# A change to a kernel

A Trainium2 kernel in raw Bass. Each change is traced through the code before it is run; then its result is given, and at the end why.

## The inputs

From the reference program:

~~~python
D_MODEL = 1024
BATCH = 1
SEQ = 256
DEPTH = 2
N_EVEN = (DEPTH + 1) // 2
N_ODD = DEPTH // 2
RMS_EPS = 1e-6
GDN_HEADS = 4
GDN_DK = 128
GDN_DV = 128
GDN_CONV = 4
GDN_CHUNK = 64
GDN_QK = GDN_HEADS * GDN_DK
GDN_VD = GDN_HEADS * GDN_DV
GDN_SPLITS = (GDN_QK, GDN_QK, GDN_VD, GDN_VD, GDN_HEADS, GDN_HEADS)
GDN_COLS = sum(GDN_SPLITS)
RWKV_HEADS = 8
RWKV_HEAD = 64
RWKV_DIM = RWKV_HEADS * RWKV_HEAD
DECAY_LORA = 32
AAA_LORA = 32
MV_LORA = 32
GATE_LORA = 96
RWKV_LN_EPS = 64e-5
RWKV_SPLITS = (RWKV_DIM, RWKV_DIM, RWKV_DIM, DECAY_LORA, AAA_LORA, GATE_LORA)
RWKV_COLS = sum(RWKV_SPLITS)
EV_COLS = GDN_COLS + RWKV_COLS
MIX_WIDTH_EVEN = GDN_VD + RWKV_DIM
DIL_PATTERNS = ((128, 1), (512, 4), (2048, 16))
N_DIL_GROUPS = len(DIL_PATTERNS)
DIL_HEADS = 8
DIL_HEAD_DIM = 64
DIL_WIDTH = DIL_HEADS * DIL_HEAD_DIM
DIL_QKV = N_DIL_GROUPS * DIL_WIDTH
OD_COLS = 3 * DIL_QKV
ATT_BLOCK = 128
ROPE_THETA = 10000.0
N_GROUPS = 4
EXPERTS_PER_GROUP = 4
EXPERT_FF = 256
~~~

The reference program's inputs, by name, type and shape:

~~~text
x: float32 [1, 256, 1024]
positions: int32 [1, 256]
ev_norm: float32 [1, 1024]
ev_w_in: float32 [1, 1024, 3752]
rwkv_vres_down: float32 [0, 1024, 32]
ev_w_out: float32 [1, 1024, 1024]
gdn_conv_w: float32 [1, 4, 1536]
gdn_A_log: float32 [1, 4]
gdn_dt_bias: float32 [1, 4]
gdn_norm: float32 [1, 128]
rwkv_mu: float32 [1, 1696]
rwkv_w0: float32 [1, 512]
rwkv_w2: float32 [1, 32, 512]
rwkv_a0: float32 [1, 512]
rwkv_a2: float32 [1, 32, 512]
rwkv_g2: float32 [1, 96, 512]
rwkv_k_k: float32 [1, 512]
rwkv_k_a: float32 [1, 512]
rwkv_r_k: float32 [1, 8, 64]
rwkv_ln_w: float32 [1, 512]
rwkv_ln_b: float32 [1, 512]
rwkv_vres_mu: float32 [0, 32]
rwkv_v0: float32 [0, 512]
rwkv_v2: float32 [0, 32, 512]
od_norm: float32 [1, 1024]
od_w_in: float32 [1, 1024, 4608]
od_w_out: float32 [1, 512, 1024]
ffn_norm: float32 [2, 1024]
moe_w_group: float32 [2, 1024, 4]
moe_w_expert: float32 [2, 4, 1024, 4]
moe_w1: float32 [2, 16, 1024, 256]
moe_w3: float32 [2, 16, 1024, 256]
moe_w2: float32 [2, 16, 256, 1024]
final_norm: float32 [1024]
~~~

## The kernel

This version passes the check below. Parts that the changes do not touch are left out, as marked.

~~~python
from contextlib import ExitStack
import numpy as np
import concourse.bass as bass
from concourse import mybir
P = 128
F32 = mybir.dt.float32
F32R = mybir.dt.float32r
I32 = mybir.dt.int32
U32 = mybir.dt.uint32
ALU = mybir.AluOpType
ACT = mybir.ActivationFunctionType
AX = mybir.AxisListType
ADD, SUB, MUL, MAX, EQ = ALU.add, ALU.subtract, ALU.mult, ALU.max, ALU.is_equal
SMALL_DMAS = 20
D = 1024
S = 256
NT = S // P
# ... lines 18 to 21 left out
RH, RD = 8, 64
# ... lines 23 to 25 left out
NG, NEG_ = 4, 4
NE = NG * NEG_
FF = 256
AH, AD, AG = 8, 64, 3
DILATIONS = (1, 4, 16)
SPAN = 128
AB = 3
# ... lines 33 to 39 left out
def constants():
# ... lines 41 to 51 left out
    parts["invf"] = np.tile((ROPE_THETA ** (-np.arange(AD // 2, dtype=np.float32) * 2.0 / AD)).astype(np.float32), (P, 1))
    parts["rank4"] = np.tile(np.array([4, 3, 2, 1], np.float32), (P, 1))
    place, at = {}, 0
# ... lines 55 to 58 left out
    for t in range(NT):
        keys = np.arange((t + 1) * P)[None, :]
        rel = (t * P + i) - keys
# ... lines 62 to 83 left out
    def made(self, name):
        return self.index[name] + 1
# ... lines 86 to 99 left out
        self.plan = plan
# ... lines 101 to 119 left out
        return self.sems["made"], self.plan.made(release)
def trunk(nc, x, positions, ev_norm, ev_w_in, ev_w_out, gdn_conv_w, gdn_A_log, gdn_dt_bias, gdn_norm, rwkv_mu,
# ... lines 122 to 128 left out
    def sem(name):
        return ctx.enter_context(nc.semaphore(name))
# ... lines 131 to 137 left out
    hn = sb("hn", [P, NT, D])
    hTh = sb("hTh", [P, KC, S], F32R)
    hTl = sb("hTl", [P, KC, S], F32R)
# ... lines 141 to 159 left out
    logitsT = sb("logitsT", [NG + NE, S])
    sgate = sb("sgate", [LORA_G, S])
    psum = ctx.enter_context(nc.psum_tensor("psum", [P, BANKS, 512], F32))
    def w_(a, n):
        return work[:, a:a + n]
    m4 = w_(0, 8192).rearrange("p (q n) -> p q n", n=512)
    tinv = w_(8192, 6144).rearrange("p (q s n) -> p q s n", s=2, n=P)
    AR = w_(14336, 2048).rearrange("p (t c s n) -> p t c s n", t=RT, c=2, s=2)
    Bt = w_(16384, 1024).rearrange("p (t n) -> p t n", t=RT)
    Kt = w_(17408, 1024).rearrange("p (t n) -> p t n", t=RT)
    KQ = w_(18432, 2048).rearrange("p (h c s n) -> p h c s n", h=GH, c=2, s=2)
    GM = w_(20480, 2048).rearrange("p (q s n) -> p q s n", s=2, n=P)
    zr = w_(22528, 1024).rearrange("p (t n) -> p t n", t=NT)
    UG = w_(23552, 1024).rearrange("p (q n) -> p q n", n=P)
    kbT = w_(24576, 1024).rearrange("p (s n) -> p s n", s=2)
    kdec = w_(25600, 512)
    Gb = w_(26112, 1536).rearrange("p (b n) -> p b n", b=3)
    l0t = w_(23552, 512).rearrange("p (q n) -> p q n", q=4)
    vrow = hn[:, 0, :].rearrange("p (t n) -> p t n", t=NT)
    gvrow = hn[:, 1, :].rearrange("p (t n) -> p t n", t=NT)
    rawB = w_(0, 12 * 257).rearrange("p (t n) -> p t n", n=257)
    rawA = w_(3084, 12 * 259).rearrange("p (t n) -> p t n", n=259)
    rawL = w_(6192, 514).rearrange("p (t n) -> p t n", n=257)
    prow = w_(7730, P)
    convv = w_(6706, 1024).rearrange("p (t n) -> p t n", t=4)
    fk, fr, fsg, fal, fd, fdx = [w_(8192 + 1024 * n, 1024).rearrange("p (t n) -> p t n", t=RT) for n in range(6)]
    fv, fe2, fkk, ft = [w_(23552 + 1024 * n, 1024).rearrange("p (t n) -> p t n", t=RT) for n in range(4)]
    gtmp = w_(20480, 2048)
    conv_out = [KQ[:, :, :, 0, :], KQ[:, :, :, 1, :], convv.rearrange("p h (c n) -> p h c n", c=2)]
    fshift = w_(16384, 1024).rearrange("p (t n) -> p t n", t=RT)
    wsb = w_(16384, 512)
    un = w_(16896, 512)
    state_r = w_(17408, 512).rearrange("p (t n) -> p t n", t=RT)
    vnew = w_(17920, 512)
    r1 = w_(26112, 512)
    state_g = w_(26624, 512).rearrange("p (h n) -> p h n", h=GH)
    tmpd = w_(27136, 512)
    ycat = w_(8192, 2048).rearrange("p (t n) -> p t n", t=NT)
    lnw, lnb = w_(18432, 512), w_(18944, 512)
    g2sb = w_(19456, 512)[0:LORA_G]
# ... lines 200 to 206 stand in the diff
    moes = w_(26112, 512).rearrange("p (t n) -> p t n", t=NT)
    moeg = w_(26624, 512).rearrange("p (t n) -> p t n", t=NT)
    sm = {}
    at = GC0 = 0
    for name, n in (("ssq", 2), ("rstd", 2), ("ab", 16), ("beta", 8), ("gx", 8), ("ga", 8), ("gg", 8), ("gc", 8),
                    ("glast", 8), ("egc", 8), ("kd", 8), ("fs", 4), ("bonus", 16), ("stat", 16), ("stat2", 16),
                    ("logits", 40), ("gm", 2), ("gt", 8), ("gt2", 2), ("goh", 8), ("ge", 8), ("gs", 2), ("pg", 2),
                    ("sel", 8), ("v1", 2), ("v2", 2), ("oh1", 8), ("oh2", 8), ("s2", 8), ("dv", 2), ("i1", 2),
                    ("i2", 2), ("inn", 8), ("gates", 32), ("posf", 2), ("mx", AB), ("nmx", AB), ("den", AB), ("rden", AB), ("eal", 4), ("mark", 2)):
        sm[name] = small[:, at:at + n]
        GC0 = at if name == "gc" else GC0
        at += n
    assert at <= 512
    sm["gc2"] = small[:, GC0:GC0 + 16]
    gates = sm["gates"].rearrange("p (t e) -> p t e", t=NT)
    eps6 = sb("eps6", [P, 1])
    made, act_read, dve_read = sem("made"), sem("act_read"), sem("dve_read")
    s_act, s_dve, s_pool = sem("act_steps"), sem("dve_steps"), sem("pool_steps")
    d_const, d_x, d_par, d_small, d_mask = sem("d_const"), sem("d_x"), sem("d_par"), sem("d_small"), sem("d_mask")
    d_fin, d_out = sem("d_fin"), sem("d_out")
    landed = [sem(f"landed{b}") for b in range(Stream.SLOTS)]
    high, low_pool, low_dve, used = sem("high"), sem("low_pool"), sem("low_dve"), sem("used")
    first_sums = sem("first_sums")
    d_late, half_done = sem("d_late"), sem("half_done")
    ones_set, pads_set, m4_zero = sem("ones_set"), sem("pads_set"), sem("m4_zero")
    router_split_h, router_split = sem("router_split_h"), sem("router_split")
    rstd_ready, hn_ready = sem("rstd_ready"), sem("hn_ready")
    mixl_ready, lorain_ready, sgate_ready = sem("mixl_ready"), sem("lorain_ready"), sem("sgate_ready")
    kksq_ready, rkr_ready, cols_ready, decay_in, decay_out = (sem("kksq_ready"), sem("rkr_ready"), sem("cols_ready"),
                                                               sem("decay_in"), sem("decay_out"))
    fv_ready, convv_ready, conv_done, silu_in, silu_exp = (sem("fv_ready"), sem("convv_ready"), sem("conv_done"),
                                                           sem("silu_in"), sem("silu_exp"))
    conv_silu, rden_ready, beta_done = sem("conv_silu"), sem("rden_ready"), sem("beta_done")
    gsq_ready, kq_ready = sem("gsq_ready"), sem("kq_ready")
    gate_in, gate_exp, g_ready, ug_ready, dt_in, dt_exp, gc_exp = (sem("gate_in"), sem("gate_exp"), sem("g_ready"),
                                                                   sem("ug_ready"), sem("dt_in"), sem("dt_exp"),
                                                                   sem("gc_exp"))
    early_done, tinv_set, level0_done = sem("early_done"), sem("tinv_set"), sem("level0_done")
    r1_ready, z_exp, ycat_ready = sem("r1_ready"), sem("z_exp"), sem("ycat_ready")
    x_ready = sem("x_ready")
    route_in, route_exp, gates_ready = sem("route_in"), sem("route_exp"), sem("gates_ready")
    root_in, root_out = sem("root_in"), sem("root_out")
    kknorm_done, kqnorm_done, gT_high, gT_low = sem("kknorm_done"), sem("kqnorm_done"), sem("gT_high"), sem("gT_low")
# ... lines 250 to 255 stand in the diff
    def plan_norm(tag):
        for n in range(4):
            plan.add(f"{tag}nt{n}", "dve")
    def plan_router(tag):
        plan.segment(6)
        plan.add(f"{tag}rt", "dve")
        plan.add(f"{tag}rl", "dve")
        plan.segment()
    INV0 = [(l, g) for l in range(LEVELS) for g in range(6)]
    plan.add("params", "dve")
    plan_norm("a")
    for n, e in (("loraA", "act"), ("ab", "act"), ("loraB", "act"), ("k0", "act"), ("k1", "act"),
                 ("wz0", "act"), ("wz1", "act"), ("az0", "act"), ("az1", "act"),
                 ("r0", "act"), ("r1", "act"), ("ss0", "act"), ("ss1", "act"), ("v0", "act"), ("v1", "act"),
                 ("gk0", "act"), ("gk1", "act"), ("gq0", "act"), ("gq1", "act"), ("vt0", "act"), ("vt1", "act"),
                 ("gv0", "act"), ("gv1", "act"), ("bon", "dve"), ("z0", "act"), ("z1", "act"),
                 ("kt0", "act"), ("bt0", "act"),
                 ("gss0", "act"), ("gss1", "act"), ("gss2", "act"), ("gss3", "act"), ("gc", "dve"),
                 ("gb0", "dve"), ("gb1", "dve"), ("gvt0", "act"), ("gvt1", "act"), ("gkt", "dve")):
        plan.add(n, e)
    for n in range(4):
        plan.add(f"ga{n}", "dve")
    for q in range(16):
        plan.add(f"m{q}", "dve")
    for n, (l, g) in enumerate(INV0):
        if n == 0:
            plan.add(f"i1_{l}_{g}", "dve")
        if n + 1 < len(INV0):
            l1, g1 = INV0[n + 1]
            plan.add(f"i1_{l1}_{g1}", "dve")
        if l:
            plan.add(f"i2_{l}_{g}", "dve")
            plan.add(f"i3_{l}_{g}", "dve")
    for n, e in (("w0", "act"), ("gz0", "dve"), ("u0", "act"), ("gs1", "act"), ("st", "dve"), ("y0", "act"),
# ... lines 290 to 300 left out
    for s in range(9):
        for t in range(NT):
            plan.add(f"s{s}{t}", "dve" if s < 6 else "act")
        if 1 <= s <= 6:
            for t in range(NT):
                plan.add(f"qt{s - 1}{t}", "act")
    HT_ = [(h, t) for h in range(AH) for t in range(NT)]
# ... lines 308 to 311 left out
    for n in range(-AB, len(HT_)):
        if n + AB < len(HT_):
            plan_scores(*HT_[n + AB])
        if 0 <= n + 1 < len(HT_):
            h, t = HT_[n + 1]
# ... lines 317 to 319 left out
        if n >= 0:
            plan.add("pv%d%d" % HT_[n], "act")
# ... lines 322 to 337 left out
    def add_tiles(c0, names):
        for j in range(4):
            unit_cols([(0, P, ev_k[:, :, c0 + P * j:c0 + P * j + P])], names[j // 2] if j % 2 else "used", "pool")
    def add_strip(src, c0, last, low_by, pool_first=0):
        for j in range(4):
            stream.add([(("chunks", 0, 512), src[:, 2 * j:2 * j + 2, c0:c0 + 512])], last if j == 3 else "used",
# ... lines 344 to 369 left out
    for c0, names in ((C_RK, "k"), (C_R, "r"), (C_RV, "v"), (C_K, "gk"), (C_Q, "gq"), (C_V, "gv")):
        add_tiles(c0, (f"{names}0", f"{names}1"))
# ... lines 372 to 394 left out
    def _(sp):
# ... lines 396 to 458 left out
        experts(1)
        sp.dma_start(w_(0, D), final_norm.partition_broadcast(P)).then_inc(d_fin, 16)
        outr = out[0].rearrange("(t p) n -> p t n", p=P)
        for t in range(NT):
            sp.wait_ge(out_ready, t + 1)
            sp.dma_start(outr[:, t, :], hn[:, t, :]).then_inc(d_out, 16)
        sp.wait_ge(d_out, 16 * NT)
    @block.gpsimd
    def _(pool):
        nc.gpsimd.memset(eps6[:, :], 1e-6)
        nc.gpsimd.memset(prow, 0.0).then_inc(pads_set, 1)
        nc.gpsimd.memset(ones[:, :], 1.0).then_inc(ones_set, 1)
        nc.gpsimd.memset(router_flat[:, 2 * KC * (NG + NE):RW], 0.0).then_inc(pads_set, 1)
        nc.gpsimd.memset(rawB[:, :, 0:1], 0.0)
        nc.gpsimd.memset(rawL[:, :, 0:1], 0.0)
        nc.gpsimd.memset(rawA[:, :, 0:3], 0.0).then_inc(pads_set, 1)
        def low_part(g):
            pool.wait_ge(*stream.high(g))
            if g >= Stream.SLOTS:
                pool.wait_ge(*stream.released(g - Stream.SLOTS))
            nc.gpsimd.tensor_tensor(wl[:, stream.slot(g), :], raw[:, stream.slot(g), :],
                                    wh[:, stream.slot(g), :].bitcast(F32), SUB).then_inc(low_pool, 1)
        for g in range(U_EVO + Stream.SLOTS):
            low_part(g)
        pool.wait_ge(router_split_h, 1)
        nc.gpsimd.tensor_tensor(routerl[:, :], router_flat[:, :], routerh[:, :].bitcast(F32), SUB
                                ).then_inc(router_split, 1)
        pool.wait_ge(early_done, 1)
        pool.wait_ge(*plan.emptied("gvt1"))
        nc.gpsimd.memset(w_(0, 8192), 0.0).then_inc(m4_zero, 1)
        pool.wait_ge(d_const, 16)
        nc.gpsimd.tensor_copy(w_(8192, 6144).rearrange("p (q n) -> p q n", n=P),
                              ident.unsqueeze(1).broadcast_to([P, 48, P])).then_inc(tinv_set, 1)
        for g in range(U_EVO + Stream.SLOTS, MOE[0] + Stream.SLOTS):
# ... lines 493 to 498 stand in the diff
                pool.wait_ge(rope_ready, n + 1)
                nc.gpsimd.tensor_tensor(qkv[:, t, 512 * s:512 * s + 512], rtmp[:, n % 2, 0, 0:512],
                                        rtmp[:, n % 2, 1, 0:512], ADD).then_inc(roped, 1)
        for g in range(MOE[1], MOE[1] + Stream.SLOTS):
            low_part(g)
    @block.scalar
    def _(act):
        steps = [0]
        def step(ins):
            steps[0] += 1
            ins.then_inc(s_act, 1)
            act.wait_ge(s_act, steps[0])
        def take(name):
            act.wait_ge(made, plan.made(name))
            return psum[:, plan.bank(name), :]
        roots = [0]
        def root(m):
            roots[0] += 1
            act.wait_ge(root_in, roots[0])
            nc.scalar.activation(m, m, ACT.Sqrt).then_inc(root_out, 1)
        def norm_squares(k):
            for t in range(NT):
                act.wait_ge(*((d_x, 16 * NT) if k == 0 else (x_ready, NT * (k - 1) + t + 1)))
                ssq, rstd = sm["ssq"][:, t:t + 1], sm["rstd"][:, t:t + 1]
                step(nc.scalar.activation(hn[:, t, :], X[:, t, :], ACT.Square, accum_out=ssq))
                step(nc.scalar.activation(ssq, ssq, ACT.Ln, scale=1.0 / D, bias=eps6[:, 0:1]))
                nc.scalar.activation(rstd, ssq, ACT.Exp, scale=-0.5).then_inc(rstd_ready, 1)
        split = [0]
        def highs(upto):
            for g in range(split[0], upto):
                high_part(g)
            split[0] = max(split[0], upto)
        def high_part(g, i=None, rounds=(6, 6)):
            s_, v = stream.landed(g)
# ... lines 533 to 536 left out
            nc.scalar.copy(wh[:, stream.slot(g), :], raw[:, stream.slot(g), :]).then_inc(high, 1)
        def columns_high(tag, k):
            if k == 0:
                act.wait_ge(d_small, 16 * SMALL_DMAS)
            for n in range(4):
                b_ = take(f"{tag}nt{n}")
                for j in range(2):
                    c = 2 * n + j
                    ins = nc.scalar.activation(hTh[:, c, :], b_[:, 256 * j:256 * j + 256], ACT.Copy,
                                               scale=gains[:, k, c:c + 1])
                ins.then_inc(half_done, 1)
# ... lines 548 to 552 left out
        nc.scalar.copy(routerh[:, :], router_flat[:, :]).then_inc(router_split_h, 1)
        b = take("loraA")
        nc.scalar.copy(rawL[0:64, 0, 1:257], b[0:64, 0:256]).then_inc(act_read, 1)
        highs(4)
        b = take("ab")
        nc.scalar.copy(sm["ab"], b[:, 0:16]).then_inc(act_read, 1)
        highs(5)
        b = take("loraB")
        nc.scalar.copy(rawL[0:96, 1, 1:257], b[0:96, 0:256]).then_inc(act_read, 1)
        def raw_tiles(buf, pad, tile, name, last):
            highs(last + 1 + Stream.SLOTS)
            b_ = take(name)
            nc.scalar.copy(buf[:, tile:tile + 2, pad:pad + 256], b_.rearrange("p (t n) -> p t n", t=2)
                           ).then_inc(act_read, 1)
# ... lines 567 to 571 left out
        for k, (name, dst) in enumerate((("wz0", fsg), ("wz1", fsg), ("az0", fal), ("az1", fal))):
            b = take(name)
            for j in range(2):
                t = 2 * (k % 2) + j
                ins = nc.scalar.activation(dst[:, t, :], b[:, 256 * j:256 * j + 256], ACT.Sigmoid,
                                           bias=par[:, P_W0 + 4 * (k // 2) + t:P_W0 + 4 * (k // 2) + t + 1])
            ins.then_inc(act_read, 1)
# ... lines 579 to 585 left out
        for k in range(2):
            b = take(f"ss{k}")
            nc.scalar.activation(ft[:, 2 * k:2 * k + 2, :], b.rearrange("p (t n) -> p t n", t=2), ACT.Ln,
                                 bias=eps6[:, 0:1]).then_inc(act_read, 1)
# ... lines 590 to 592 left out
        nc.scalar.activation(ft, ft, ACT.Exp, scale=-0.5).then_inc(kknorm_done, 1)
        act.wait_ge(decay_in, 1)
        nc.scalar.activation(fe2, fd, ACT.Exp, scale=-DECAY).then_inc(decay_out, 1)
        act.wait_ge(decay_out, 1)
        nc.scalar.activation(fd, fd, ACT.Exp, scale=DECAY).then_inc(decay_out, 1)
        nc.scalar.activation(fdx, fdx, ACT.Exp, scale=-DECAY).then_inc(decay_out, 1)
        act.wait_ge(decay_in, 2)
        nc.scalar.activation(sm["fs"], sm["fs"], ACT.Exp, scale=-DECAY).then_inc(decay_out, 1)
# ... lines 601 to 605 left out
        for t in range(NT):
            b = take(f"vt{t}")
            nc.scalar.copy(vrow[:, t, :], b).then_inc(act_read, 1)
# ... lines 609 to 611 left out
        for t in range(NT):
            b = take(f"z{t}")
            nc.scalar.activation(zr[:, t, :], b, ACT.Silu).then_inc(act_read, 1)
# ... lines 615 to 617 left out
        for s, name in enumerate(("kt0", "bt0")):
            b = take(name)
            nc.scalar.copy(kbT[:, s, :], b).then_inc(act_read, 1)
        nc.scalar.activation(sm["eal"], gab[:, 0, :], ACT.Exp).then_inc(gate_exp, 1)
        act.wait_ge(gate_in, 1)
        nc.scalar.activation(sm["ga"], sm["gg"], ACT.Exp, scale=-1.0).then_inc(gate_exp, 1)
        act.wait_ge(gate_exp, 2)
        nc.scalar.activation(sm["ga"], sm["ga"], ACT.Ln, bias=1.0).then_inc(gate_exp, 1)
        for m in range(4):
            b = take(f"gss{m}")
            nc.scalar.activation(gtmp[:, 512 * m:512 * m + 512], b, ACT.Ln, bias=eps6[:, 0:1]).then_inc(act_read, 1)
        act.wait_ge(*plan.emptied("gss3"))
        nc.scalar.activation(gtmp, gtmp, ACT.Exp, scale=-0.5).then_inc(kqnorm_done, 1)
        act.wait_ge(dt_in, 1)
        nc.scalar.activation(GM[:, :, 1, :], GM[:, :, 1, :], ACT.Exp).then_inc(dt_exp, 1)
        nc.scalar.activation(sm["egc"], sm["gc"], ACT.Exp).then_inc(gc_exp, 1)
        nc.scalar.activation(sm["kd"], sm["kd"], ACT.Exp).then_inc(gc_exp, 1)
        for t in range(NT):
            b = take(f"gvt{t}")
            nc.scalar.copy(gvrow[:, t, :], b).then_inc(act_read, 1)
        b = take("w0")
        nc.scalar.copy(wsb, b).then_inc(act_read, 1)
        b = take("u0")
        nc.scalar.mul(un, b, -1.0).then_inc(act_read, 1)
        b = take("gs1")
        nc.scalar.copy(state_g.rearrange("p h n -> p (h n)"), b).then_inc(act_read, 1)
        b = take("y0")
        nc.scalar.copy(ycat[:, 0, 512:1024], b).then_inc(act_read, 1)
        b = take("go0")
        nc.scalar.copy(ycat[:, 0, 0:512], b).then_inc(act_read, 1)
        b = take("w1")
        nc.scalar.copy(wsb, b).then_inc(act_read, 1)
        b = take("u1")
        nc.scalar.mul(un, b, -1.0).then_inc(act_read, 1)
        b = take("go1")
        nc.scalar.copy(ycat[:, 1, 0:512], b).then_inc(act_read, 1)
        b = take("y1")
        nc.scalar.copy(ycat[:, 1, 512:1024], b).then_inc(act_read, 1)
        root(sm["stat"][:, 0:8])
        root(sm["stat2"])
        for n in range(4):
            b = take(f"yt{n}")
            nc.scalar.copy(hTh[:, 2 * n:2 * n + 2, :], b.rearrange("p (c n) -> p c n", c=2)).then_inc(half_done, 1)
        highs(MOE[0])
        def moe(layer):
            act.wait_ge(route_in, 2 * layer + 1)
            nc.scalar.activation(sm["ge"], sm["ge"], ACT.Exp).then_inc(route_exp, 1)
            highs(MOE[layer] + 6)
            act.wait_ge(route_in, 2 * layer + 2)
            nc.scalar.activation(sm["dv"], sm["dv"], ACT.Exp).then_inc(route_exp, 1)
            def hidden_highs(e, us, i=None):
                for u in us:
                    g = step_unit(layer, e, u)
                    high_part(g, i, (2 * LANDED_PER_STEP[u % 3], 2 * RELEASED_PER_STEP[stream.units[g - 3][1]]))
            def silu(e, i=None):
                v = NE * layer + e + 1
                act.wait_ge(h_made, v if i is None else i * 2 + v)
                nc.scalar.activation(moes, psum[:, 4 + 2 * (e % 2):6 + 2 * (e % 2), 0:FF],
                                     ACT.Silu).then_inc(silu_done, 1)
            def transposed_high(e, i=None):
                v = NE * layer + e + 1
                act.wait_ge(gT_made, v if i is None else i * 2 + v)
                if e or layer:
                    act.wait_ge(y_made, v - 1 if i is None else i * 2 + v - 1)
                nc.scalar.copy(moegTh[:, :, :, :].rearrange("p t k n -> p t (k n)"),
                               psum[:, 4 + 2 * (e % 2):6 + 2 * (e % 2), 0:FF]).then_inc(gT_high, 1)
            def act_step(e, i=None):
                hidden_highs(e, range(3) if e > 1 else (2,), i)
                transposed_high(e - 1, i)
                hidden_highs(e, range(3, 6), i)
                silu(e, i)
            silu(0)
            act_step(1)
            with act.Fori(0, NE // 2 - 1) as i:
                act_step(2, i)
                act_step(3, i)
            split[0] = step_unit(layer, NE, 0)
            transposed_high(NE - 1)
            highs(step_unit(layer, NE, 0) + 2)
        norm_squares(1)
        highs(MOE[0] + Stream.SLOTS)
        columns_high("b", 1)
        moe(0)
        norm_squares(2)
        highs(U_OD + Stream.SLOTS)
# ... lines 703 to 712 stand in the diff
                    highs(min(U_OD + 4 * s + 4 + Stream.SLOTS, MOE[1]))
                if s >= 6:
                    b = take(f"s{s}{t}")
                    nc.scalar.copy(qkv[:, t, 512 * s:512 * s + 512], b).then_inc(act_read, 1)
            if 1 <= s <= 6:
                for t in range(NT):
                    copy_qkT(s - 1, t)
        def exponentials(n):
            h, t = HT_[n]
            keys = AG * P * (t + 1)
            act.wait_ge(scores_ready, n + 1)
# ... lines 724 to 742 stand in the diff
            if 0 <= n + 1 < len(HT_):
                transposed_probs(n + 1)
            if n >= 0:
# ... lines 746 to 752 stand in the diff
            nc.scalar.copy(hTh[:, 2 * n:2 * n + 2, :], b.rearrange("p (c n) -> p c n", c=2)).then_inc(half_done, 1)
        highs(MOE[1])
        norm_squares(3)
        highs(MOE[1] + Stream.SLOTS)
        columns_high("d", 3)
        moe(1)
        norm_squares(4)
    @block.tensor
    def _(pe):
        seen = {}
        def fill(name):
            for s_, v in plan.must_be_empty(name):
                if v > seen.get(id(s_), 0):
                    seen[id(s_)] = v
                    pe.wait_ge(s_, v)
            return psum[:, plan.bank(name), :]
        def mm(out_, lhsT, rhs, start=True, stop=True, shared=False):
            return nc.tensor.matmul(out_, lhsT, rhs, start=start, stop=stop, skip_group_check=shared)
        def norm_columns(tag, k):
            banks = [fill(f"{tag}nt{n}") for n in range(4)]
            for t in range(NT):
                pe.wait_ge(hn_ready, NT * k + t + 1)
                for c in range(KC):
                    at_ = 256 * (c % 2) + P * t
                    ins = nc.tensor.transpose(banks[c // 2][:, at_:at_ + P], hn[:, t, P * c:P * c + P], ident)
                    if t == NT - 1 and c % 2:
                        ins.then_inc(made, 1)
        def unit(g, i=None):
            s_, v = stream.low(g)
            pe.wait_ge(s_, v if i is None else i * 12 + v)
        def mm3(out_, lh, ll, rh, rl, start, stop, shared=False):
            mm(out_, lh, rh, start, False, shared)
            mm(out_, lh, rl, False, False, shared)
            return mm(out_, ll, rh, False, stop, shared)
# ... lines 787 to 796 left out
        def row_strip(names, g):
            banks = [fill(name) for name in names]
            for j in range(4):
                unit(g + j)
                h_, l_ = view(wh, g + j, "chunks"), view(wl, g + j, "chunks")
                for t in range(NT):
                    v_ = slice(P * t, P * t + P)
# ... lines 804 to 811 left out
        def row_block(names, g, n):
            banks = [fill(name) for name in names]
            for c in range(n):
                unit(g + c)
                h_, l_ = view(wh, g + c, "row"), view(wl, g + c, "row")
                for t in range(NT):
                    v_ = slice(P * t, P * t + P)
                    for half in range(2):
                        w = slice(512 * half, 512 * half + 512)
# ... lines 821 to 836 left out
        for t in range(NT):
            for c in range(KC):
                v_ = slice(P * t, P * t + P)
                ins = mm3(b[:, 8 * t:8 * t + 8], hTh[:, c, v_], hTl[:, c, v_], h_[:, c, 64:72], l_[:, c, 64:72],
                          c == 0, c == KC - 1)
        ins.then_inc(made, 1)
# ... lines 843 to 847 left out
        for name, lo, hi in (("wz", 0, 32), ("az", 32, 64)):
            for k in range(2):
                b = fill(f"{name}{k}")
                for j in range(2):
                    c0 = P * (2 * k + j)
                    ins = mm(b[:, 256 * j:256 * j + 256], loraw[lo:hi, c0:c0 + P], fe2[lo:hi, 0, :])
                ins.then_inc(made, 1)
# ... lines 855 to 857 left out
        for k in range(2):
            b = fill(f"ss{k}")
            for j in range(2):
                ins = mm(b[:, 256 * j:256 * j + 256], const("heads64"), ft[:, 2 * k + j, :])
            ins.then_inc(made, 1)
# ... lines 863 to 880 left out
        for t in range(NT):
            for j in range(RT):
                ins = mm(b[:, 8 * t + 2 * j:8 * t + 2 * j + 2], fr[:, j, P * t:P * t + P],
                         const("heads64")[:, 0:P:RD])
        ins.then_inc(made, 1)
# ... lines 886 to 891 left out
        for m in range(4):
            b = fill(f"gss{m}")
            mm(b, ones[:, :], gtmp[:, 512 * m:512 * m + 512]).then_inc(made, 1)
        pe.wait_ge(g_ready, 1)
        b = fill("gc")
        mm(b[:, 0:8], const("incl"), sm["gx"])
        mm(b[:, 8:16], ones[:, :], sm["gx"]).then_inc(made, 1)
        pe.wait_ge(ug_ready, 1)
        for m in range(2):
            b = fill(f"gb{m}")
            mm(b, ones[:, :], UG[:, 4 * m:4 * m + 4, :]).then_inc(made, 1)
# ... lines 903 to 907 left out
        for n in range(4):
            b = fill(f"ga{n}")
            for j in range(2):
                q = 2 * n + j
                c, h = q // GH, q % GH
                ins = mm(b[:, 256 * j:256 * j + 256], KQ[:, h, c, 0, :], KQ[:, h, c, :, :])
            ins.then_inc(made, 1)
        for q in range(16):
            c, h = q // RH, q % RH
            j, lo = h // 2, RD * (h % 2)
            b = fill(f"m{q}")
            mm(b[:, 0:256], Bt[lo:lo + RD, j, P * c:P * c + P], AR[lo:lo + RD, j, c, :, :])
            mm(b[:, 256:512], Kt[lo:lo + RD, j, P * c:P * c + P], AR[lo:lo + RD, j, c, :, :]).then_inc(made, 1)
        def lt(q):
            return m4[:, q, 0:P] if q < 16 else GM[:, q - 16, 0, :]
        def inv1(n):
# ... lines 924 to 927 left out
            for j in range(4):
                q = 4 * g + j
                ins_ = mm(b_[:, P * j:P * j + P], lt(q), tinv[:, q, 0, :])
# ... lines 931 to 934 left out
        for n, (l, g) in enumerate(INV0):
# ... lines 936 to 940 left out
            for k, name in enumerate(("i2", "i3")):
                b = fill(f"{name}_{l}_{g}")
                for j in range(2):
                    q = 4 * g + 2 * k + j
                    gm = Gb[:, n % 3, P * (2 * k + j):P * (2 * k + j) + P]
                    if l < LEVELS - 1:
                        mm(b[:, 256 * j:256 * j + P], tinv[:, q, 1, :], gm)
                    ins = mm(b[:, 256 * j + P:256 * j + 256], gm, tinv[:, q, 1, :])
                ins.then_inc(made, 1)
        pe.wait_ge(*plan.emptied(f"i3_{LEVELS - 1}_5"))
        def hcol(h):
            return slice(RD * h, RD * h + RD)
        def rw_w(c):
# ... lines 954 to 956 left out
            for h in range(RH):
                if c and h % 2 == 0:
                    mm(b_[:, P * (h // 2):P * (h // 2) + P], AR[:, h // 2, 1, 0, :], state_r[:, h // 2, :], True, False,
                       True)
                ins_ = mm(b_[:, hcol(h)], m4[:, 8 * c + h, 256:384], vrow[:, c, hcol(h)], c == 0, True, c == 1)
            ins_.then_inc(made, 1)
        def rw_u(c):
            pe.wait_ge(*plan.emptied(f"w{c}"))
            b_ = fill(f"u{c}")
            for h in range(RH):
                ins_ = mm(b_[:, hcol(h)], tinv[:, 8 * c + h, 1, :], wsb[:, hcol(h)])
            ins_.then_inc(made, 1)
        def rw_y(c):
            b_ = fill(f"y{c}")
            pe.wait_ge(*plan.emptied(f"u{c}"))
            for h in range(RH):
                if c and h % 2 == 0:
                    mm(b_[:, P * (h // 2):P * (h // 2) + P], AR[:, h // 2, 1, 1, :], state_r[:, h // 2, :], True, False,
                       True)
                mm(b_[:, hcol(h)], m4[:, 8 * c + h, 384:512], vrow[:, c, hcol(h)], c == 0, False, c == 1)
                ins_ = mm(b_[:, hcol(h)], m4[:, 8 * c + h, 128:256], un[:, hcol(h)], False, True, c == 1)
            ins_.then_inc(made, 1)
        def gcol(h):
            return slice(GD * h, GD * h + GD)
        def gd(name, lhs, rhs):
            b_ = fill(name)
            for h in range(GH):
                ins_ = mm(b_[:, gcol(h)], lhs(h), rhs(h))
# ... lines 985 to 992 left out
        for j in range(RT):
            mm(b[:, P * j:P * j + P], kbT[:, 0, P * j:P * j + P], vrow[:, 0, P * j:P * j + P], True, False)
            ins = mm(b[:, P * j:P * j + P], kbT[:, 1, P * j:P * j + P], un[:, P * j:P * j + P], False, True)
        ins.then_inc(made, 1)
# ... lines 997 to 1010 left out
        for t in range(NT):
            b = fill(f"lg{t}")
            mm(b, sgate[:, P * t:P * t + P], g2sb[:, :]).then_inc(made, 1)
        pe.wait_ge(ycat_ready, 1)
        for n in range(4):
            b = fill(f"yt{n}")
            for j in range(2):
                for t in range(NT):
                    c = 2 * n + j
                    ins = nc.tensor.transpose(b[:, 256 * j + P * t:256 * j + P * t + P],
                                              ycat[:, t, P * c:P * c + P], ident)
            ins.then_inc(made, 1)
        pe.wait_ge(*plan.emptied("yt3"))
        row_block([f"op{t}{half}" for t in range(NT) for half in range(2)], U_EVO, KC)
        def router_logits(tag, layer):
            pe.wait_ge(*plan.emptied(f"{tag}nt3"))
            pe.wait_ge(router_split, 1)
            b_ = fill(f"{tag}rt")[:, 0:S]
            for c in range(KC):
                v_ = slice((NG + NE) * (KC * layer + c), (NG + NE) * (KC * layer + c) + P)
# ... lines 1031 to 1039 left out
        def moe(tag, layer):
            def hidden(e, us, i=None):
                for u in us:
# ... lines 1043 to 1048 left out
                    for t in range(NT):
                        v_ = slice(P * t, P * t + P)
# ... lines 1051 to 1073 left out
            def down_tile(t, k, h_, l_, start):
                for half in range(2):
                    w = slice(512 * half, 512 * half + 512)
# ... lines 1077 to 1084 left out
                    for k in range(2):
                        g = step_unit(layer, NE, k)
                        ins_ = down_tile(t, k, view(wh, g, "row"), view(wl, g, "row"), False)
                        if t == 0 and k == 1:
                            ins_.then_inc(first_sums, 1)
                        elif t:
                            ins_.then_inc(y_made if k else used, 1)
            def pe_step(e, i=None):
                hidden(e, range(2), i)
                gated_transposes(e - 1, i)
                hidden(e, range(2, 4), i)
                down(e - 1, i)
            router_logits(tag, layer)
            hidden(0, range(2))
            router_rows(tag)
            hidden(0, range(2, 4))
            pe.wait_ge(*plan.emptied(f"{tag}rl"))
            pe_step(1)
            with pe.Fori(0, NE // 2 - 1) as i:
                pe_step(2, i)
                pe_step(3, i)
            gated_transposes(NE - 1)
            last_down()
        norm_columns("b", 1)
        moe("b", 0)
        norm_columns("c", 2)
        pe.wait_ge(*plan.emptied("cnt3"))
        def qk_transposes(s, t):
            pe.wait_ge(roped, NT * s + t + 1)
            four_transposes(f"qt{s}{t}", lambda j: qkv[:, t, 512 * s + P * j:512 * s + P * j + P])
        for s in range(9):
            row_strip((f"s{s}0", f"s{s}1"), U_OD + 4 * s)
            if 1 <= s <= 6:
                for t in range(NT):
# ... lines 1119 to 1132 stand in the diff
        pe.wait_ge(*plan.emptied("s81"))
        def prob_transposes(n):
            h, t = HT_[n]
            pe.wait_ge(probs_ready, n + 1)
            b_ = fill(f"pt{h}{t}a")
            for j in range(AG * (t + 1)):
                if j == 4:
                    b_ = fill(f"pt{h}{t}b")
                ins_ = nc.tensor.transpose(b_[:, P * (j % 4):P * (j % 4) + P], probs[:, n % AB, P * j:P * j + P], ident)
                if j in ((2,) if t == 0 else (3, 5)):
                    ins_.then_inc(made, 1)
        for n in range(-AB, len(HT_)):
            if n + AB < len(HT_):
                scores(*HT_[n + AB])
            if 0 <= n + 1 < len(HT_):
                prob_transposes(n + 1)
            if n >= 0:
                h, t = HT_[n]
                pe.wait_ge(*plan.emptied(f"pt{h}{t}{'b' if t else 'a'}"))
# ... lines 1152 to 1159 stand in the diff
        for n in range(2):
            b = fill(f"at{n}")
            for j in range(2):
                for t in range(NT):
                    c = 2 * n + j
                    ins = nc.tensor.transpose(b[:, 256 * j + P * t:256 * j + P * t + P],
                                              arow[:, t, P * c:P * c + P], ident)
            ins.then_inc(made, 1)
        pe.wait_ge(*plan.emptied("at1"))
        row_block([f"ao{t}{half}" for t in range(NT) for half in range(2)], U_ODO, 4)
        norm_columns("d", 3)
        moe("d", 1)
    @block.vector
    def _(dve):
        counts = {}
        def then(ins, s_=None):
            s_ = s_ or s_dve
            counts[id(s_)] = counts.get(id(s_), 0) + 1
            ins.then_inc(s_, 1)
            dve.wait_ge(s_, counts[id(s_)])
        V = nc.vector
        def take(name):
            dve.wait_ge(made, plan.made(name))
            return psum[:, plan.bank(name), :]
        def tt(o, a, b_, op, s_=None):
            then(V.tensor_tensor(o, a, b_, op), s_)
        def ts(o, a, s1, s2, op0, op1=None, s_=None):
            if op1 is None:
                then(V.tensor_scalar(o, a, s1, None, op0), s_)
            else:
                then(V.tensor_scalar(o, a, s1, s2, op0, op1), s_)
        def stt(o, a, s1, b_, op0, op1, s_=None):
            then(V.scalar_tensor_tensor(out=o, in0=a, scalar=s1, in1=b_, op0=op0, op1=op1), s_)
        def reduce(o, a, op, s_=None):
# ... lines 1194 to 1200 left out
        def rms_rows(tag, k):
            for t in range(NT):
                dve.wait_ge(rstd_ready, NT * k + t + 1)
                ts(hn[:, t, :].rearrange("q (c p) -> q p c", c=KC), X[:, t, :].rearrange("q (p c) -> q p c", c=KC),
                   sm["rstd"][:, t:t + 1], None, MUL, s_=hn_ready)
            for n in range(4):
# ... lines 1207 to 1209 left out
                for j in range(2):
                    c = 2 * n + j
                    ins = V.scalar_tensor_tensor(out=hTl[:, c, :], in0=b_[:, 256 * j:256 * j + 256],
                                                 scalar=gains[:, k, c:c + 1], in1=hTh[:, c, :].bitcast(F32),
                                                 op0=MUL, op1=SUB)
                then(ins, dve_read)
# ... lines 1216 to 1255 left out
        for j in range(RT):
            for c in range(2):
                v = slice(CH * c, CH * c + CH)
# ... lines 1259 to 1357 left out
        for n, (l, g) in enumerate(INV0):
            if n + 1 < len(INV0):
                masked_product(n + 1)
            v = slice(4 * g, 4 * g + 4)
# ... lines 1362 to 1452 left out
        def route(tag, layer):
            b_ = take(f"{tag}rt")
            then(V.tensor_copy(logitsT[:, :], b_[0:NG + NE, 0:S]), dve_read)
# ... lines 1456 to 1484 left out
            for t in range(NT):
                ins = V.tensor_tensor(gates[:, t, :].rearrange("p (g e) -> p g e", g=NG),
                                      pairs(sm["goh"])[:, t, :].unsqueeze(2).broadcast_to([P, NG, 4]),
                                      pairs(sm["inn"])[:, t, :].unsqueeze(1).broadcast_to([P, NG, 4]), MUL)
                then(ins)
# ... lines 1490 to 1529 left out
        half_d = AD // 2
# ... lines 1531 to 1541 left out
        p2 = float(np.float32(np.round((two_pi - p1) * 2 ** 21) / 2 ** 21))
        p3 = two_pi - p1 - p2
        for part in (p1, p2, p3):
            stt(ang, turns, -part, ang, MUL, ADD)
        ts(sin_, ang, -3.14159, 3.14159, MAX, ALU.min)
        stt(cos_, sin_, -1.0, sin_, MUL, MAX)
        ts(cos_, cos_, -1.0, float(np.pi / 2), MUL, ADD, s_=trig_in)
        dve.wait_ge(trig_done, 1)
        ccos = w_(24704, 128).rearrange("p (t n) -> p t n", t=NT)
        csin = w_(24832, 128).rearrange("p (t n) -> p t n", t=NT)
        for a in range(2):
            then(V.tensor_copy(ccos[:, :, 32 * a:32 * a + 32], pairs(cos_)))
            ts(csin[:, :, 32 * a:32 * a + 32], pairs(sin_), 1.0 if a else -1.0, None, MUL)
        for s in range(6):
            for t in range(NT):
                n = NT * s + t
                lows(U_OD + 4 * s + 4 + Stream.SLOTS)
                b = take(f"s{s}{t}").rearrange("p (h a n) -> p h a n", h=8, a=2)
                if n >= 2:
                    dve.wait_ge(roped, n - 1)
                o = rtmp[:, n % 2, :, 0:512].rearrange("p s (h a n) -> p s h a n", h=8, a=2)
                for a in range(2):
                    cb = ccos[:, t, 32 * a:32 * a + 32].unsqueeze(1).broadcast_to([P, 8, 32])
                    sb_ = csin[:, t, 32 * a:32 * a + 32].unsqueeze(1).broadcast_to([P, 8, 32])
                    then(V.tensor_tensor(o[:, 0, :, a, :], b[:, :, a, :], cb, MUL))
                    ins = V.tensor_tensor(o[:, 1, :, a, :], b[:, :, 1 - a, :], sb_, MUL)
                    if a == 0:
                        then(ins)
                then(ins, dve_read)
                then(V.memset(sm["mark"], 0.0), rope_ready)
        lows(U_ODO + Stream.SLOTS)
        dve.wait_ge(d_mask, 16)
        def masked_scores(n):
            h, t = HT_[n]
            nk = P * (t + 1)
# ... lines 1577 to 1585 stand in the diff
                stt(o[:, 512:768], b_[:, 0:256], float(AD) ** -0.5, masks[:, m0 + 512:m0 + 768], MUL, ADD, s_=dve_read)
            v = slice(n % AB, n % AB + 1)
            reduce(sm["mx"][:, v], o[:, 0:AG * nk], MAX)
            ts(sm["nmx"][:, v], sm["mx"][:, v], -1.0, None, MUL, s_=scores_ready)
        for n in range(-AB, len(HT_)):
            if n >= 0:
                dve.wait_ge(probs_ready, n + 1)
                if n >= AB:
                    dve.wait_ge(*plan.emptied("pv%d%d" % HT_[n - AB]))
                v = slice(n % AB, n % AB + 1)
                then(V.reciprocal(sm["rden"][:, v], sm["den"][:, v]), rden_ready)
            if n + AB < len(HT_):
                masked_scores(n + AB)
        columns_low_of([f"at{n}" for n in range(2)])
        lows(MOE[1])
        add_residual("ao")
        rms_rows("d", 3)
        moe("d", 1)
        dve.wait_ge(d_fin, 16)
        for t in range(NT):
            dve.wait_ge(rstd_ready, NT * 4 + t + 1)
            stt(hn[:, t, :], X[:, t, :], sm["rstd"][:, t:t + 1], w_(0, D), MUL, MUL, s_=out_ready)
_INS = ['x', 'positions', 'ev_norm', 'ev_w_in', 'ev_w_out', 'gdn_conv_w', 'gdn_A_log', 'gdn_dt_bias', 'gdn_norm',
        'rwkv_mu', 'rwkv_w0', 'rwkv_w2', 'rwkv_a0', 'rwkv_a2', 'rwkv_g2', 'rwkv_k_k', 'rwkv_k_a', 'rwkv_r_k',
        'rwkv_ln_w', 'rwkv_ln_b', 'od_norm', 'od_w_in', 'od_w_out', 'ffn_norm', 'moe_w_group', 'moe_w_expert',
        'moe_w1', 'moe_w3', 'moe_w2', 'final_norm']
def kernel(**inputs):
    import numpy as _np
    import concourse.bacc as _bacc
    from concourse import mybir as _mybir
    from concourse.bass_utils import run_bass_kernel_spmd as _run
    nc = _bacc.Bacc("TRN2", target_bir_lowering=False, num_devices=1)
    arrays, args = {}, []
    given = {name: _np.ascontiguousarray(inputs[name]) for name in _INS}
# ... lines 1620 to 1623 left out
    args.append(nc.dram_tensor("out_0_dram", (1, S, D), _mybir.dt.float32, kind="ExternalOutput").ap())
# ... lines 1625 to 1627 left out
~~~

## The check

Each version is built for the chip and then run in the instruction-level simulator with its race detector on. The run must end, and the outputs must be finite and agree with the reference within bounds. A version can fail by a data race, a semaphore race, a deadlock, NaN or inf, wrong values, a read of memory that it has not written, or a refusal by the build. The simulator fills memory that was never written with NaN and refuses most reads of bytes that still belong to an earlier tile.

## Change 1, to the kernel above

~~~diff
--- before.py
+++ after.py
@@ -200,7 +200,9 @@
     qkv = w_(0, 2 * 4608).rearrange("p (t n) -> p t n", t=NT)
     qkT = w_(9216, 6144).rearrange("p (i n) -> p i n", n=S)
     masks = w_(15360, 1152)
-    probs, pT, scs = [w_(a, 768 * AB).rearrange("p (b n) -> p b n", b=AB) for a in (16512, 18816, 24960)]
+    probs = w_(16512, 768 * AB).rearrange("p (b n) -> p b n", b=AB)
+    pT, scs = [w_(a, 768 * 2).rearrange("p (b n) -> p b n", b=2) for a in (18816, 24960)]
+    q_odd = [hn[:, n // 4, S * (n % 4):S * (n % 4) + S] for n in range(8)] + [w_(26496 + S * n, S) for n in range(4)]
     rtmp = w_(21120, 2048).rearrange("p (b s n) -> p b s n", b=2, s=2)
     trig = w_(23168, 512)
     arow = w_(23680, 1024).rearrange("p (t n) -> p t n", t=NT)
@@ -250,6 +252,7 @@
     columns_low = sem("columns_low")
     h_made, silu_done, g_made, gT_made, gT_copied, y_made = (sem("h_made"), sem("silu_done"), sem("g_made"),
                                                              sem("gT_made"), sem("gT_copied"), sem("y_made"))
+    q_zeros = sem("q_zeros")
     trig_in, trig_done, rope_ready, roped = sem("trig_in"), sem("trig_done"), sem("rope_ready"), sem("roped")
     scores_ready, probs_ready, out_ready = sem("scores_ready"), sem("probs_ready"), sem("out_ready")
     plan = PsumPlan({"act": act_read, "dve": dve_read})
@@ -493,6 +496,10 @@
             low_part(g)
         for g in range(U_OD, U_OD + Stream.SLOTS):
             low_part(g)
+        pool.wait_ge(made, plan.made("cnt3"))
+        nc.gpsimd.memset(qkT[:, 0:12, :], 0.0).then_inc(q_zeros, 1)
+        nc.gpsimd.memset(w_(26496, 4 * S), 0.0).then_inc(q_zeros, 1)
+        nc.gpsimd.memset(hn[:, :, :], 0.0).then_inc(q_zeros, 1)
         for s in range(6):
             for t in range(NT):
                 n = NT * s + t
@@ -703,10 +710,16 @@
         columns_high("c", 2)
         act.wait_ge(trig_in, 1)
         nc.scalar.activation(trig[:, 128:256], trig[:, 128:256], ACT.Sin).then_inc(trig_done, 1)
+        act.wait_ge(q_zeros, 3)
         def copy_qkT(s, t):
-            b = take(f"qt{s}{t}")
-            nc.scalar.copy(qkT[:, 4 * s:4 * s + 4, P * t:P * t + P],
-                           b.rearrange("p (j n) -> p j n", j=4)).then_inc(act_read, 1)
+            b = take(f"qt{s}{t}").rearrange("p (j n) -> p j n", j=4)
+            tokens = slice(P * t, P * t + P)
+            if s >= AG:
+                nc.scalar.copy(qkT[:, 4 * s:4 * s + 4, tokens], b).then_inc(act_read, 1)
+            else:
+                nc.scalar.copy(qkT[0:AD, 4 * s:4 * s + 4, tokens], b[0:AD])
+                o = hn[AD:P, s, :] if s < 2 else w_(26496, 4 * S)[AD:P]
+                nc.scalar.copy(o.rearrange("p (j n) -> p j n", j=4)[:, :, tokens], b[AD:P]).then_inc(act_read, 1)
         for s in range(9):
             for t in range(NT):
                 if t == 0:
@@ -724,19 +737,19 @@
             if n >= AB:
                 act.wait_ge(made, plan.made("pt%d%d%s" % (*HT_[n - AB], "b" if HT_[n - AB][1] else "a")))
                 act.wait_ge(rden_ready, n - AB + 1)
-            nc.scalar.activation(probs[:, n % AB, 0:keys], scs[:, n % AB, 0:keys], ACT.Exp,
+            nc.scalar.activation(probs[:, n % AB, 0:keys], scs[:, n % 2, 0:keys], ACT.Exp,
                                  bias=sm["nmx"][:, n % AB:n % AB + 1],
                                  accum_out=sm["den"][:, n % AB:n % AB + 1]).then_inc(probs_ready, 1)
         def transposed_probs(n):
             h, t = HT_[n]
             b_ = take(f"pt{h}{t}a")
-            if n >= AB:
-                act.wait_ge(made, plan.made("pv%d%d" % HT_[n - AB]))
+            if n >= 2:
+                act.wait_ge(made, plan.made("pv%d%d" % HT_[n - 2]))
             w = 384 if t == 0 else 512
-            nc.scalar.copy(pT[:, n % AB, 0:w], b_[:, 0:w]).then_inc(act_read, 1)
+            nc.scalar.copy(pT[:, n % 2, 0:w], b_[:, 0:w]).then_inc(act_read, 1)
             if t:
                 b_ = take(f"pt{h}{t}b")
-                nc.scalar.copy(pT[:, n % AB, 512:768], b_[:, 0:256]).then_inc(act_read, 1)
+                nc.scalar.copy(pT[:, n % 2, 512:768], b_[:, 0:256]).then_inc(act_read, 1)
         for n in range(-2, len(HT_)):
             if n + 2 < len(HT_):
                 exponentials(n + 2)
@@ -746,7 +759,8 @@
                 h, t = HT_[n]
                 b = take(f"pv{h}{t}")
                 act.wait_ge(rden_ready, n + 1)
-                nc.scalar.activation(arow[:, t, AD * h:AD * h + AD], b[:, 0:AD], ACT.Copy,
+                v = slice(AD * (h % 2), AD * (h % 2) + AD)
+                nc.scalar.activation(arow[:, t, AD * h:AD * h + AD], b[:, v], ACT.Copy,
                                      scale=sm["rden"][:, n % AB:n % AB + 1]).then_inc(act_read, 1)
         for n in range(2):
             b = take(f"at{n}")
@@ -1119,14 +1133,14 @@
                     qk_transposes(s - 1, t)
         def scores(h, t):
             nk = P * (t + 1)
-            j, lo = h // 2, AD * (h % 2)
+            j = h // 2
             b_ = fill(f"sc{h}{t}a")
             for g in range(AG):
                 if t and g == 2:
                     b_ = fill(f"sc{h}{t}b")
                 at_ = nk * g if not (t and g == 2) else 0
-                ins_ = mm(b_[:, at_:at_ + nk], qkT[lo:lo + AD, 4 * g + j, P * t:P * t + P],
-                          qkT[lo:lo + AD, 12 + 4 * g + j, 0:nk])
+                q_ = q_odd[4 * g + j] if h % 2 else qkT[:, 4 * g + j, :]
+                ins_ = mm(b_[:, at_:at_ + nk], q_[:, P * t:P * t + P], qkT[:, 12 + 4 * g + j, 0:nk])
                 if g == 2 or (t and g == 1):
                     ins_.then_inc(made, 1)
         pe.wait_ge(*plan.emptied("qt51"))
@@ -1152,8 +1166,8 @@
                 b = fill(f"pv{h}{t}")
                 for j in range(AG * (t + 1)):
                     g, kt = j // (t + 1), j % (t + 1)
-                    c0 = 3072 + 512 * g + AD * h
-                    ins = mm(b[:, 0:AD], pT[:, n % AB, P * j:P * j + P], qkv[:, kt, c0:c0 + AD], j == 0,
+                    c0 = 3072 + 512 * g + P * (h // 2)
+                    ins = mm(b[:, 0:P], pT[:, n % 2, P * j:P * j + P], qkv[:, kt, c0:c0 + P], j == 0,
                              j == AG * (t + 1) - 1)
                 ins.then_inc(made, 1)
         pe.wait_ge(*plan.emptied("pv71"))
@@ -1577,9 +1591,9 @@
             m0 = 384 * t
             b_ = take(f"sc{h}{t}a")
             w = 384 if t == 0 else 512
-            if n >= AB:
-                dve.wait_ge(probs_ready, n - AB + 1)
-            o = scs[:, n % AB, :]
+            if n >= 2:
+                dve.wait_ge(probs_ready, n - 1)
+            o = scs[:, n % 2, :]
             stt(o[:, 0:w], b_[:, 0:w], float(AD) ** -0.5, masks[:, m0:m0 + w], MUL, ADD, s_=dve_read)
             if t:
                 b_ = take(f"sc{h}{t}b")
~~~

### Trace

1. Hunks in order.
- Layout: `pT` and `scs` shrink to 2 slots of 768 words; `probs` keeps 3. New `q_odd`: eight 256-word pieces of `hn`, four at work 26496.
- New semaphore `q_zeros`.
- Pool: waits `made` for "cnt3", then three memsets (`qkT[:, 0:12, :]`, `w_(26496, 1024)`, all of `hn`), each incrementing `q_zeros`.
- ACT: waits `q_zeros` >= 3; `copy_qkT` for s < 3 splits the copy: partitions 0:64 to `qkT`, 64:128 to `hn` or work 26496.
- ACT: `scs` and `pT` indexed n % 2; the `pT` wait moves to pv[n-2].
- ACT: pv evacuation reads columns `AD*(h%2)` onward.
- PE `scores`: K = 128 operands, `q_odd` for odd heads.
- PE pv: 128 output columns, `pT[:, n % 2]`.
- DVE `masked_scores`: slot n % 2, wait `probs_ready` >= n-1.

2. Layout in words. `pT` covers 18816..20352, below `rtmp` at 21120. `scs` covers 24960..26496. The `q_odd` tail covers 26496..27520, inside the old `scs` end 27264 plus 256; `tmpd` already reaches 27648, so the range is in bounds.

3. The Pool memsets, question: what last touched these bytes? The only new wait is `made` >= made("cnt3"), incremented by the last PE transpose in `norm_columns("c", 2)`. Those transposes are the readers of `hn`, and a skill page states matmuls complete in program order, so all reads of `hn` are finished. The writes of `hn` by `norm_squares(2)` and `rms_rows` precede them through `rstd_ready` and `hn_ready`. `columns_high` and the low-part `scalar_tensor_tensor` read PSUM, `gains` and `hTh`, not `hn`. Work 26496..27520 overlaps `moes` (26112..26624) and `moeg` (26624..27136) of layer 0. `moes` is written by ACT `silu` and `moeg` is consumed by PE `gated_transposes`; the final PE use precedes `last_down()`, which precedes cnt3 on PE, and `x_ready`/`hn_ready` carry the DVE side forward. The DVE MoE body is left out. `qkT[:, 0:12]` is 9216..12288, earlier `tinv` space, in parts also `ycat` and `fr`/`fsg`/`fal`; the address of `moegTh` is left out, but PE reads of it complete before cnt3. The three memsets write disjoint bytes, so no Pool-to-Pool ordering is needed.

4. Can the new Pool wait block its own producer? Pool has issued `low_part` up to U_OD+SLOTS-1 before the wait. cnt3 needs `hn_ready` and empty banks, not later Pool work. ACT waits `q_zeros` after the Sin, which needs only `trig_in` from DVE. Pool then enters the rope loop. No cycle forms here.

5. `copy_qkT`, s = 0: the first copy writes `qkT[0:64, 0:4, tokens]`, the second `hn[64:128, 0]` viewed (j=4, n=256). `q_odd[n]` = `hn[:, n//4, 256*(n%4):]`, so s=1, j=2 lands in `q_odd[6]` = 4g+j with g=1. For s=2, `q_odd[8+j]` = 26496+256j. The indices match. Both writes follow `q_zeros` >= 3. Start partitions 0 and 64 with 64 partitions each, input and output aligned, fp32 into SBUF: legal.

6. The first of the two copies carries no increment. Question: is its PSUM read and SBUF write covered? The second copy increments `act_read` once, so the plan count is unchanged. The Trainium skill, "PSUM — Partial Sum Buffer", states the ScalarE queue is strict FIFO; the two copies touch disjoint partitions, and the consumer waits on the later one through `pe.wait_ge(*plan.emptied("qt51"))` and `fill`. `columns_high` has two writes under one `half_done` in the same form. The increment on the later instruction closes it.

7. Scores values. Even head: lhsT `qkT[:, 4g+j]` holds head 2j in rows 0:64 and zeros in 64:128; rhs holds both heads' keys, finite, written for s=3..5 on all partitions. The sum gives the even head only. Odd head: `q_odd` has zeros in 0:64. Output [128, nk], nk <= 256. `hn` is next written in `norm_squares(3)`, after ACT has taken at0/at1, which follow all scores on PE.

8. pv values. c0 = 3072+512g+128*(h//2); maximum 4096+384+128 = 4608, the edge of `qkv`. Columns 0:64 belong to head 2j and 64:128 to head 2j+1; ACT picks by h%2. One group per bank, start at j == 0.

9. `pT` slots. `transposed_probs(m)` writes slot m%2 after `made` for pv[m-2], the last reader. In ACT trip n it runs m = n+1, needing pv[n-1], issued in PE trip n-1. PE pv[n] waits `emptied(pt..)`. Trip m=2: waits pv[0]. Slot reuse is closed by that wait.

10. `scs` slots and the deadlock question. DVE trip n: reciprocal(n) after `probs_ready` >= n+1, then `masked_scores(n+3)`, now waiting `probs_ready` >= n+2, that is exponentials(n+1), the last reader of slot (n+3)%2. ACT trip k: exponentials(k+2), transposed_probs(k+1), pv(k) waiting `rden_ready` >= k+1.
- DVE prologue: ms(0), ms(1) free; ms(2) waits exp(0), issued in ACT trip -2 after `scores_ready` >= 1. Met.
- DVE trip 0: recip(0), ms(3) waits exp(1), ACT trip -1. Met.
- ACT trip 0: exp(2) needs ms(2), done; pv(0) needs recip(0), done.
- Middle, DVE trip 7: recip(7) needs exp(7) and emptied pv(4); ms(10) needs exp(8), ACT trip 6. That needs ms(8) (DVE trip 5), recip(5), pt(5), and ACT trip 5 finished, pv(5) needing recip(5). All are earlier on DVE.
- Last: ms(15) in DVE trip 12 needs exp(13), ACT trip 11, same pattern.

11. PSUM banks in that chain. ms now empties score banks one exponential later. PE trip n: scores(n+3), pt(n+1), pv(n). `fill` for sc(n+3) waits earlier banks. The plan order mirrors PE order, so a fill waits on an earlier entry's release. Question: does ms(m) depend on a PE item after a fill that needs it? ms(m) needs exp(m-2), ACT trip m-4, behind ACT trip m-5, which needs pt(m-4) and pv(m-5), both in PE trip m-5; exp(m-2) needs pt(m-5). sc(m) is made in PE trip m-3. Every PE dependency of ms(m) precedes sc(m) itself, so no fill waiting on its release can sit ahead of them.

12. `mx`, `nmx`, `den` stay on n%3. ms(m) overwrites `nmx` slot read by exp(m-3); the new wait on exp(m-2) is later in the ACT FIFO and counts m-1 completions, so it covers the removed wait. `probs_ready` has a single incrementing engine.

13. Weighing. Indices, zero padding, slot reuse and wait chains all close. The riskiest new access is the Pool memset over work 26496 (overlapping layer-0 MoE scratch) and `qkT`, closed by `pool.wait_ge(made, plan.made("cnt3"))`; next is the uncounted first copy, closed by the `act_read` increment on its successor. The forecast is a pass, with a data race as the leading alternative.

Verdict before the run: it passes the check (chance of passing: 72 in 100).

### Result

The version passed the check.

## Why change 1 passed

A near version failed with a data race:

~~~text
RaceCondition: Serialization hazard (Pool instruction with Q7 core 4 writing SBUF partitions 64-79 then Pool instruction with Q7 core 0 writing SBUF partitions 64-79): the earlier instruction is Pool instruction #59 and engine Pool is only synchronized with Pool instructions through #56 when the current instruction issues; two Q7 cores both reading, or both writing, the same 16 SBUF partitions at the same time can corrupt data and hang the Pool engine (seen on trn2 hardware). Make the Pool engine wait for the earlier instruction's completion before it issues the current one.
Earlier instruction:
[cut]
~~~

From that version to this one:

~~~diff
--- before.py
+++ after.py
@@ -498,7 +498,7 @@
             low_part(g)
         pool.wait_ge(made, plan.made("cnt3"))
-        nc.gpsimd.memset(qkT[AD:P, 0:12, :], 0.0).then_inc(q_zeros, 1)
-        nc.gpsimd.memset(w_(26496, 4 * S)[0:AD], 0.0)
-        nc.gpsimd.memset(hn[0:AD, :, :], 0.0).then_inc(q_zeros, 1)
+        nc.gpsimd.memset(qkT[:, 0:12, :], 0.0).then_inc(q_zeros, 1)
+        nc.gpsimd.memset(w_(26496, 4 * S), 0.0).then_inc(q_zeros, 1)
+        nc.gpsimd.memset(hn[:, :, :], 0.0).then_inc(q_zeros, 1)
         for s in range(6):
             for t in range(NT):
@@ -711,4 +711,5 @@
         act.wait_ge(trig_in, 1)
         nc.scalar.activation(trig[:, 128:256], trig[:, 128:256], ACT.Sin).then_inc(trig_done, 1)
+        act.wait_ge(q_zeros, 3)
         def copy_qkT(s, t):
             b = take(f"qt{s}{t}").rearrange("p (j n) -> p j n", j=4)
@@ -1143,5 +1144,4 @@
                 if g == 2 or (t and g == 1):
                     ins_.then_inc(made, 1)
-        pe.wait_ge(q_zeros, 2)
         pe.wait_ge(*plan.emptied("qt51"))
         pe.wait_ge(*plan.emptied("s81"))
~~~

The three new Pool memsets issue back to back with no wait between them, and `low_part` and the rope `tensor_tensor` stand on either side. The rule comes from the message: two Q7 cores must not both write, or both read, the same 16 partitions at once. Cores are counted from the operand's start partition. The Trainium skill's GPSIMD Engine Reference adds that consecutive Pool instructions are no barrier between cores.

In the passing version `qkT[:, 0:12, :]`, `w_(26496, 4 * S)` and `hn[:, :, :]` all start at partition 0 and span 128. Core 4 alone writes partitions 64-79 in each.

The near version wrote `qkT[AD:P, 0:12, :]`, which starts at 64, so core 0 writes 64-79. The message names core 4 first, then core 0. The earlier instruction is likely the full-partition `tensor_tensor` of the last `low_part`; its text is cut. `pool.wait_ge(made, plan.made("cnt3"))` waits on PE, not on Pool. The message speaks of partitions, not bytes, so the hazard stands even for disjoint bytes; it is real on trn2.

Full-width zeroing now overlaps what `copy_qkT` writes. `act.wait_ge(q_zeros, 3)` orders all three memsets before those copies. The pass was in the simulator; the chip is not run.

The trace in hindsight. The outcome was reached with an incomplete reason at the riskiest place. Step 3 says "disjoint bytes, so no Pool-to-Pool ordering is needed". The reason is incomplete: the message shows a hazard per 16 partitions whatever the bytes, and the memsets are safe from that hazard because each starts at partition 0, keeping one core per group. Step 13 therefore credited the `cnt3` wait alone. Steps 5, 9 and 10 hold on recount and carried the forecast. Step 3 also rested on left-out lines: the DVE MoE body and the address of `moegTh`. Step 11 assumed the order of left-out plan lines. The result settles these, and step 6's uncounted first copy, for the simulator only.

To carry over. When adding Pool memsets or copies, compare each operand's start partition with those of the neighbouring Pool instructions: a different start puts a different Q7 core on any 16 partitions that both operands cover, and if both instructions write them, or both read them, that needs a wait on the earlier instruction's completion or an explicit drain, even for disjoint bytes. When zero padding is widened over bytes another engine fills, check that the filler waits for every memset.
